# A change to a kernel

A Trainium2 kernel in raw Bass. Each change is traced through the code before it is run; then its result is given, and at the end why.

## The inputs

From the reference program:

~~~python
D_MODEL = 1024
BATCH = 1
SEQ = 1024
DEPTH = 1
CHUNK = 64
N_META = 16
N_HEADS = 8
HEAD_DIM = 64
V_HEAD_DIM = 2 * HEAD_DIM
QK_COLS = N_HEADS * 2 * HEAD_DIM
ATTN_WIDTH = N_HEADS * V_HEAD_DIM
ROPE_DIMS = HEAD_DIM // 4
ROPE_THETA = 500000.0
Q_BLOCK = 128
NEG_INF = -1e30
CONV_WIDTH = D_MODEL
CONV_K = 31
SPLIT_IDX = [QK_COLS, 2 * QK_COLS, 2 * QK_COLS + ATTN_WIDTH,
             2 * QK_COLS + ATTN_WIDTH + 2 * CONV_WIDTH]
IN_COLS = 2 * QK_COLS + ATTN_WIDTH + 2 * CONV_WIDTH + 2 * D_MODEL
PEER_HEADS = 8
PEER_KEYS = 128
PEER_N = PEER_KEYS * PEER_KEYS
PEER_DKEY = 256
PEER_TOPK = 16
PEER_TOKEN_BLOCK = 128
LN_EPS = 1e-5
DEEPNORM_ALPHA = (2 * DEPTH) ** 0.25
DEEPNORM_BETA = (8 * DEPTH) ** -0.25
kernel_name = "hybrid_diffattn_conformer_peer_block"
~~~

The reference program's inputs, by name, type and shape:

~~~text
x: float32 [1, 1024, 1024]
meta: float32 [16, 1024]
ln_in_g: float32 [1024]
ln_in_b: float32 [1024]
w_in: float32 [1, 1024, 7168]
b_in: float32 [1, 7168]
lambda_q1: float32 [1, 64]
lambda_k1: float32 [1, 64]
lambda_q2: float32 [1, 64]
lambda_k2: float32 [1, 64]
subln_g: float32 [1, 128]
w_attn_proj: float32 [1, 1024, 1024]
dw_kernel: float32 [1, 31, 1024]
dw_bias: float32 [1, 1024]
conv_ln_g: float32 [1, 1024]
conv_ln_b: float32 [1, 1024]
w_conv_proj: float32 [1, 1024, 1024]
b_conv_proj: float32 [1, 1024]
w_out: float32 [1, 1024, 1024]
b_out: float32 [1, 1024]
ln1_g: float32 [1, 1024]
ln1_b: float32 [1, 1024]
peer_wq: float32 [1, 1024, 2048]
peer_subkeys: float32 [1, 8, 2, 128, 128]
peer_u: float32 [1, 16384, 1024]
peer_v: float32 [1, 16384, 1024]
ln2_g: float32 [1, 1024]
ln2_b: float32 [1, 1024]
~~~

## The kernel

This version passes the check below. Parts that the changes do not touch are left out, as marked.

~~~python
import math
from contextlib import ExitStack
import concourse.bass as bass
from concourse import mybir
F32 = mybir.dt.float32
F32R = mybir.dt.float32r
BF16 = mybir.dt.bfloat16
U32 = mybir.dt.uint32
ACT = mybir.ActivationFunctionType
ALU = mybir.AluOpType
AX = mybir.AxisListType
ds = bass.ds
P = 128
D = 1024
KD = D // P
T = 1024
TT = T // P
M = 16
L = T + M
CHUNK = 64
HEADS = 8
HD = 64
ROT = HD // 8
TAPS = 31
PAD = TAPS - 1
K = 16
KEYS = 128
# ... lines 28 to 30 left out
GT = 64
# ... lines 32 to 34 left out
LAM_INIT = 0.8 - 0.6 * math.exp(0.0)
BANK = 512
LOWEST = -3.0e38
O_LIMIT = 1.6e18
class Chain:
    def __init__(self, eng, sem, base=0):
        self.eng, self.sem, self.base, self.n = eng, sem, base, 0
    def mark(self, ins):
        ins.then_inc(self.sem, 1)
        self.n += 1
        return self.base + self.n
    def then(self, ins, apart=False):
        self.eng.wait_ge(self.sem, self.mark(ins))
        if apart:
            self.eng.nop(nofuse=True)
class Map:
    def __init__(self, nc, at=0):
        self.nc, self.at = nc, at
    def take(self, name, shape, dt=F32):
        n = 2 if dt == BF16 else 4
        for s in shape[1:]:
            n *= s
        h = self.nc.alloc_sbuf_tensor_at(name, shape, dt, offset=self.at)
        self.at += (n + 31) // 32 * 32
        return h
def row(ap, n=P):
    return ap.rearrange("(o d) -> o d", o=1).to_broadcast([n, ap.shape[0]])
def matmul3(nc, out, ws, xs, n):
    for a in range(n):
        for j, (w, x) in enumerate(((ws[0], xs[0]), (ws[0], xs[1]), (ws[1], xs[0]))):
            ins = nc.tensor.matmul(out, w(a), x(a), start=(a == 0 and j == 0), stop=(a == n - 1 and j == 2))
    return ins
def norm_in(nc, sem, A, hT, h_dram, identity, at):
# ... lines 68 to 76 left out
    with nc.psum_tensor("ni_tp", [P, 4, BANK], F32) as tp:
# ... lines 78 to 80 left out
        chain = sem("ni_chain")
# ... lines 82 to 95 left out
        with nc.Block() as block:
# ... lines 97 to 119 left out
            def _(dve):
# ... lines 121 to 138 left out
                def low(t, u, n):
                    for f in range(2):
                        ps, hi, lo = half(t, u, f, n)
                        dve.wait_ge(hi_done, t * 2 + f + 1)
                        nc.vector.tensor_tensor(lo, ps, hi.bitcast(F32), ALU.subtract).then_inc(lo_done, 1)
# ... lines 144 to 160 left out
            def _(act):
# ... lines 162 to 164 left out
                def high(t, u, n):
                    for f in range(2):
                        ps, hi, _ = half(t, u, f, n)
                        act.wait_ge(tr_done, t * 2 + f + 1)
                        act.nop(nofuse=True)
                        nc.scalar.activation(hi, ps, ACT.Copy).then_inc(hi_done, 1)
# ... lines 171 to 181 left out
            def _(pe):
# ... lines 183 to 192 left out
                with pe.Fori(0, TT // 2) as i:
                    for u in range(2):
                        turn(i * 2 + u, u, P)
                turn(TT, 0, M)
def mix(nc, sem, A, hT, identity, o_dram, y_dram, at):
    m = Map(nc, at)
    w_raw = m.take("w_raw", [P, KD, 3 * P])
    w_head = [m.take(f"w_head{j}", [P, KD, 3 * P], F32R) for j in range(2)]
    g_raw = m.take("g_raw", [P, KD, 2 * P])
    w_glu = [m.take(f"w_glu{j}", [P, KD, 2 * P], F32R) for j in range(2)]
    b_head = m.take("b_head", [P, 3 * P])
    qkv = m.take("qkv", [P, TT + 1, 3 * P])
    qT = m.take("qT", [P, T])
# ... lines 206 to 212 stand in the diff
    glu_a = m.take("glu_a", [P, L])
    u_pad = m.take("u_pad", [P, PAD + L])
    y_sum = m.take("y_sum", [P, T])
    o_head = m.take("o_head", [P, TT, P])
    cos_t = m.take("cos_t", [P, TT + 1, ROT])
    sin_t = m.take("sin_t", [P, TT + 1, ROT])
    rot = m.take("rot", [P, 4, (TT + 1) * 4 * ROT])
    negmax = m.take("negmax", [P, 4])
    sums = m.take("sums", [P, 4])
    rr = m.take("rr", [P, 2])
    lamv = m.take("lamv", [P, 4, HD])
    lamp = m.take("lamp", [P, 2, HD])
# ... lines 225 to 249 stand in the diff
        s_done, mx_done, ex_done = sem("mx_s_done"), sem("mx_mx"), sem("mx_ex")
        w_done = sem("mx_w_done")
        wt, wt_ev = sem("mx_wt"), sem("mx_wt_ev")
        o_done, o_ev = sem("mx_o_done"), sem("mx_o_ev")
        chain = sem("mx_chain")
        pre = sem("mx_pre")
        lam_e = sem("mx_lam_e")
        init = sem("mx_init")
# ... lines 258 to 320 stand in the diff
                    for b in range(5):
                        bank = OB if b % 2 else TB
                        if b >= 2:
                            pe.wait_ge(tq_ev, h * 5 + b - 1)
                        if b == 4:
                            pe.nop(nofuse=True)
                            ins = nc.tensor.transpose(bank[:, 0:M], qkv[0:M, TT, P:2 * P], identity[0:M, 0:M])
                        else:
                            for c in range(4):
                                ins = nc.tensor.transpose(bank[:, c * P:c * P + P],
# ... lines 331 to 356 stand in the diff
                        pe.wait_ge(o_ev, h * TT + i)
                        for b in range(nbatch[i]):
                            if b:
                                pe.wait_ge(wt_ev, seen + 1)
                            for j in range(4 * b, min(4 * b + 4, i + 1)):
                                ins = nc.tensor.transpose(TB[:, j % 4 * P:j % 4 * P + P],
                                                          mixed[:, j * P:j * P + P], identity[:, :])
                            ins.then_inc(wt, 1)
# ... lines 365 to 401 stand in the diff
                        bank = OB if b % 2 else TB
                        if b == 4:
                            nc.scalar.activation(kT[:, T:L], bank[:, 0:M], ACT.Copy).then_inc(tq_ev, 1)
                        else:
# ... lines 406 to 428 stand in the diff
                        n = min(4, i + 1) * P
# ... lines 430 to 489 stand in the diff
                    tmp = [rot[:, j, :].rearrange("p (t x d) -> p t x d", t=TT + 1, x=4) for j in range(4)]
                    for j, (a, b) in enumerate(((r1, bc[0]), (r2, bc[1]), (r2, bc[0]), (r1, bc[1]))):
                        ins = nc.vector.tensor_tensor(tmp[j], a, b, ALU.mult)
# ... lines 493 to 536 stand in the diff
    sq = m.take("br_sq", [P, 2, TT, P])
    ms = m.take("br_ms", [P, 5, TT * HEADS])
    sub_g = m.take("br_g", [P, 2])
    chan = m.take("br_chan", [P, 2, HEADS])
    ones = m.take("br_ones", [P, P])
    sqc = m.take("br_sqc", [P, 2, T])
    rstd = m.take("br_rstd", [P, T])
    eps = m.take("br_eps", [P, 1])
    with nc.psum_tensor("br_t", [P, 2, BANK], F32) as TB, nc.psum_tensor("br_mean", [P, T], F32) as MEAN, \
            nc.psum_tensor("br_var", [P, T], F32) as VAR:
        y_in = [sem(f"br_y_in{j}") for j in range(4)]
# ... lines 548 to 551 left out
        chain = sem("br_chain")
# ... lines 553 to 561 left out
        tr, tr_ev = sem("br_tr"), sem("br_tr_ev")
        z_done = sem("br_z")
        NH = TT * HEADS
        with nc.Block() as block:
# ... lines 566 to 572 stand in the diff
                sp.dma_start(chan[:, :, :], A["chan"][:, 5:7, :]).then_inc(par_in, 16)
            @block.vector
            def _(dve):
                c = Chain(dve, chain)
                nc.vector.memset(ones[:, :], 1.0 / D).then_inc(ready, 1)
                dve.wait_ge(par_in, 32)
                nc.vector.tensor_scalar(sub_g[:, 1:2], sub_g[:, 0:1], 1.0 - LAM_INIT, None, ALU.mult).then_inc(g8, 1)
                for h in range(HEADS):
                    o = slice(h * TT, h * TT + TT)
# ... lines 582 to 584 left out
                    c.then(nc.vector.tensor_tensor(sq[:, 0, :, :], sq[:, 0, :, :], sq[:, 0, :, :], ALU.mult))
                    c.then(nc.vector.tensor_reduce(ms[:, 0, o], sq[:, 0, :, :], AX.X, ALU.add))
                    dve.wait_ge(small_sq, h + 1)
                    nc.vector.tensor_reduce(ms[:, 3, o], sq[:, 1, :, :], AX.X, ALU.add).then_inc(summed, 1)
# ... lines 589 to 594 left out
                nc.vector.tensor_tensor(ms[:, 1, :], ms[:, 1, :], ms[:, 0, :], ALU.add).then_inc(root, 1)
# ... lines 596 to 600 left out
                for h in range(HEADS):
                    nc.vector.tensor_tensor(yconv[:, h, :], yconv[:, h, :], MEAN[:, :], ALU.subtract).then_inc(cent, 1)
# ... lines 603 to 606 left out
                nc.vector.tensor_tensor(o2, o2, ms[:, 2, :].unsqueeze(2).to_broadcast([P, NH, P]),
                                        ALU.mult).then_inc(o_norm, 1)
                dve.wait_ge(rooted, 2)
                c.then(nc.vector.reciprocal(rstd[:, :], rstd[:, :]))
                for h in range(HEADS):
                    nc.vector.tensor_tensor(yconv[:, h, :], yconv[:, h, :], rstd[:, :], ALU.mult).then_inc(z_done, 1)
# ... lines 613 to 642 left out
            def _(act):
                for h in range(HEADS):
                    act.wait_ge(o_in[h], 16)
                    act.wait_ge(summed, h)
                    nc.scalar.activation(sq[:, 1, :, :], oall[:, h, :, :], ACT.Square,
                                         scale=2.0 ** -70).then_inc(small_sq, 1)
# ... lines 649 to 660 left out
                for h in range(HEADS):
                    for f in range(2):
                        act.wait_ge(tr, n + 1)
                        nc.scalar.activation(oT[:, h, f * BANK:f * BANK + BANK], TB[:, n % 2, :], ACT.Copy,
                                             scale=sub_g[:, 1:2]).then_inc(tr_ev, 1)
                        n += 1
                for h in range(HEADS):
                    act.wait_ge(z_done, h + 1)
                    nc.scalar.activation(yconv[:, h, :], yconv[:, h, :], ACT.Silu, bias=chan[:, 1, h:h + 1],
                                         scale=chan[:, 0, h:h + 1])
# ... lines 671 to 673 left out
def merge(nc, sem, A, hT, oT, zT, m_dram, at):
    m = Map(nc, at)
    g_raw = m.take("mg_g_raw", [P, 2, KD, 2 * P])
# ... lines 677 to 681 left out
    part = m.take("mg_part", [P, 2, 2, BANK])
    done = m.take("mg_done", [P, 2, BANK])
    bias = m.take("mg_bias", [P, 3, HEADS])
    half = m.take("mg_half", [P, 3, HEADS])
    with nc.psum_tensor("mg_ps", [P, 2, 4, BANK], F32) as PS:
        par_in = sem("mg_par")
        w_in = [sem("mg_w_in0"), sem("mg_w_in1")]
        halved = sem("mg_halved")
        gh, gl = sem("mg_gh"), sem("mg_gl")
        gate_pr = sem("mg_gate_pr")
        pr = sem("mg_pr")
        th_done, cd_done = sem("mg_th_done"), sem("mg_cd_done")
# ... lines 694 to 701 left out
                def load(t, u):
                    for dst, name in ((g_raw, "w_gate"), (wa, "w_attn"), (wc, "w_conv")):
                        sp.dma_start(dst[:, u, :, :], A[name][ds(t, 1)].rearrange("o p k c -> (o p) k c")
                                     ).then_inc(w_in[u], 16)
# ... lines 706 to 740 left out
                def high(t, u, i):
                    act.wait_ge(w_in[u], i * 48 + 48)
                    act.wait_ge(gate_pr, t * 2)
                    nc.scalar.activation(wg[0][:, :, :], g_raw[:, u, :, :], ACT.Copy).then_inc(gh, 1)
# ... lines 745 to 779 left out
                def low(t, u):
                    dve.wait_ge(gh, t + 1)
                    nc.vector.tensor_tensor(wg[1][:, :, :], g_raw[:, u, :, :], wg[0][:, :, :].bitcast(F32),
                                            ALU.subtract).then_inc(gl, 1)
# ... lines 784 to 808 left out
def project(nc, sem, A, m_dram, identity, h_dram, h1T, acc_dram, at):
# ... lines 810 to 820 left out
    with nc.psum_tensor("pj_y", [P, 2, D], F32) as Y, nc.psum_tensor("pj_t", [P, 4, BANK], F32) as TB:
        par_in, h_ld = sem("pj_par"), [sem("pj_h_in0"), sem("pj_h_in1")]
        mw_in = [sem(f"pj_mw_in{k}") for k in range(KD)]
        y_done, r_done = sem("pj_y_done"), sem("pj_r_done")
        chain, root, rooted = sem("pj_chain"), sem("pj_root"), sem("pj_rooted")
# ... lines 826 to 880 left out
                def low(t):
                    for f in range(2):
                        ps, hi, lo = half(t, f)
                        dve.wait_ge(hi_done, 2 * t + f + 1)
                        nc.vector.tensor_tensor(lo, ps, hi.bitcast(F32), ALU.subtract).then_inc(lo_done, 1)
# ... lines 886 to 933 left out
    def load(self, sp, A, first, n, slot):
        sp.wait_ge(self.low_made, n)
        sp.dma_start(self.raw[:, slot, :, :], A["u_t"][ds(n + first, 1)].rearrange("o p k e -> (o p) k e")
                     ).then_inc(self.u_in[slot], 16)
    def high(self, act, n, slot, i):
        act.wait_ge(self.u_in[slot], i * 16 + 16)
        act.wait_ge(self.up_done, n * E2 + (0 if self.splits == 2 else E2))
        self.nc.scalar.activation(self.parts[0][:, slot % self.splits, :, :], self.raw[:, slot, :, :],
                                  ACT.Copy).then_inc(self.high_made, 1)
    def low(self, dve, n, slot):
        dve.wait_ge(self.high_made, n + 1)
        x = slot % self.splits
        self.nc.vector.tensor_tensor(self.parts[1][:, x, :, :], self.raw[:, slot, :, :],
                                     self.parts[0][:, x, :, :].bitcast(F32), ALU.subtract).then_inc(self.low_made, 1)
    def up(self, pe, n, slot, first=0, last=E2 * 2 * KD):
# ... lines 949 to 968 left out
        pool.nop(nofuse=True)
        pool.dma_start(a_dram[ds(n + first, 1)].rearrange("o p j t -> (o p) (j t)"),
                       self.coef[:, slot, :, :].rearrange("p j t -> p (j t)")).then_inc(self.stored[slot], 16)
def search(nc, sem, A, h1T, a_dram, identity, picks, at):
# ... lines 973 to 975 left out
    with nc.psum_tensor("se_a", [P, E2, T], F32) as PA, nc.psum_tensor("se_q", [P, 2, BANK], F32) as Q, \
# ... lines 977 to 985 left out
        cv = m.take("se_cv", [P, TT, K])
# ... lines 987 to 1000 left out
        w_in = [sem("se_w_in0"), sem("se_w_in1")]
        wh, wl = sem("se_wh"), sem("se_wl")
        q_done, q_ev, s_done, s_ev = (sem("se_" + x) for x in ("q_done", "q_ev", "s_done", "s_ev"))
        chain = sem("se_chain")
# ... lines 1005 to 1010 left out
                def load(x, u):
                    sp.dma_start(raw[:, u, :, :], A["w_query"][ds(x, 1)].rearrange("o p k c -> (o p) k c")
                                 ).then_inc(w_in[u], 16)
                    sp.dma_start(sub[:, u, :], A["subkeys"][ds(x, 1)].rearrange("o p c -> (o p) c")
                                 ).then_inc(w_in[u], 16)
# ... lines 1016 to 1076 left out
                def high(h, u):
                    act.wait_ge(w_in[u], h * 32 + 32)
                    nc.scalar.activation(wq[0][:, u, :, :], raw[:, u, :, :], ACT.Copy).then_inc(wh, 1)
# ... lines 1080 to 1086 left out
                def exps(h):
                    act.wait_ge(ex, h + 1)
                    nc.scalar.activation(pick[:, 2, :, :], pick[:, 2, :, :], ACT.Exp).then_inc(exd, 1)
# ... lines 1090 to 1135 left out
                def low(x, u):
                    dve.wait_ge(wh, x + 1)
                    nc.vector.tensor_tensor(wq[1][:, u, :, :], raw[:, u, :, :], wq[0][:, u, :, :].bitcast(F32),
                                            ALU.subtract).then_inc(wl, 1)
# ... lines 1140 to 1202 left out
def gates(nc, sem, A, h1T, picks, g_dram, a_dram, at):
    QUADS = GT // 4
    m = Map(nc, at)
    with nc.psum_tensor("gt_a", [P, E2, T], F32) as PA, nc.psum_tensor("gt_ps", [P, 4, BANK], F32) as PS:
# ... lines 1207 to 1211 left out
        part = m.take("gt_part", [P, 3, GT])
        par_in, chain = sem("gt_par"), sem("gt_chain")
# ... lines 1214 to 1291 left out
def experts_ahead(nc, sem, A, acc, g_dram, a_dram, acc_dram, at):
# ... lines 1293 to 1298 left out
    with nc.psum_tensor("ea_f", [P, 4, D], F32) as PF:
        acc_in = sem("ea_acc_in")
        v_in = sem("ea_v_in")
        g_in = [sem("ea_g_in0"), sem("ea_g_in1")]
# ... lines 1303 to 1387 left out
def experts(nc, sem, A, h1T, acc, g_dram, at):
# ... lines 1389 to 1401 left out
    with nc.psum_tensor("ex_a", [P, E2, T], F32) as PA, nc.psum_tensor("ex_f", [P, 2, D], F32) as PF:
        u_in = [sem("ex_u_in0"), sem("ex_u_in1")]
        v_in = [sem("ex_v_in0"), sem("ex_v_in1")]
        g_in = [sem("ex_g_in0"), sem("ex_g_in1")]
# ... lines 1406 to 1413 left out
        with nc.Block() as block:
# ... lines 1415 to 1483 left out
            def _(dve):
# ... lines 1485 to 1491 left out
                def add(s):
# ... lines 1493 to 1495 left out
                def rest(s, u, i):
# ... lines 1497 to 1499 left out
                    nc.vector.tensor_tensor(c4, c4, gate[:, u, :, :, :].rearrange("p g j t -> p j g t"),
                                            ALU.mult).then_inc(gated, 1)
                    dve.wait_ge(vh, s + 1)
                    nc.vector.tensor_tensor(v_lo[:, :, :], v_raw[:, u, :, :], v_hi[:, :, :].bitcast(F32),
                                            ALU.subtract).then_inc(vl, 1)
                    dve.wait_ge(ch, s + 1)
                    nc.vector.tensor_tensor(c_lo[:, :, :], coef[:, :, :], c_hi[:, :, :].bitcast(F32),
                                            ALU.subtract).then_inc(cl, 1)
# ... lines 1508 to 1520 left out
def norm_out(nc, sem, A, acc, out, at):
# ... lines 1522 to 1526 left out
    par_in, chain = sem("no_par"), sem("no_chain")
    root, rooted, ready = sem("no_root"), sem("no_rooted"), sem("no_ready")
    y_out = sem("no_out")
    with nc.Block() as block:
        @block.sync
        def _(sp):
# ... lines 1533 to 1535 left out
            for t in range(TT):
                sp.wait_ge(ready, t + 1)
                sp.dma_start(o[t], acc[:, t, :]).then_inc(y_out, 16)
            sp.wait_ge(y_out, 16 * TT)
        @block.vector
        def _(dve):
            dve.wait_ge(par_in, 32)
            c = Chain(dve, chain)
# ... lines 1544 to 1551 left out
def encoder_block(nc, A, out, stop=None):
    ctx = ExitStack()
    with ctx:
        def sem(name):
            return nc.alloc_semaphore(name=name)
# ... lines 1557 to 1563 stand in the diff
        a_dram = dram("a_dram", [AHEAD, P, E2, T])
        g_dram = dram("g_dram", [P, GROUPS, KEYS, GT])
        W = KD * T * 4
        WL = KD * L * 4
        ident_at, top = 16512, 229344
        at = ident_at + P * 4
        identity = Map(nc, ident_at).take("identity", [P, P])
        hT = [Map(nc, at + j * WL).take(f"hT{j}", [P, KD, L], F32R) for j in range(2)]
        a1 = at + 2 * WL
        oT = Map(nc, a1).take("oT", [P, HEADS, T])
        yconv = Map(nc, a1 + W).take("yconv", [P, HEADS, T])
        h1T = [Map(nc, at + j * W).take(f"h1T{j}", [P, KD, T], F32R) for j in range(2)]
        a2 = at + 2 * W
        acc = Map(nc, a2).take("acc", [P, TT, D])
        picks = Map(nc, top - 3 * T * 4).take("picks", [P, 3, T])
        with nc.cleanup_on_exit():
            norm_in(nc, sem, A, hT, h_dram, identity, a1)
            mix(nc, sem, A, hT, identity, o_dram, y_dram, a1)
        with nc.cleanup_on_exit():
            branch(nc, sem, A, identity, o_dram, y_dram, yconv, oT, a1 + 2 * W)
            merge(nc, sem, A, hT, oT, yconv, m_dram, a1 + 2 * W)
# ... lines 1585 to 1613 left out
        "w_qkv": tiles(w[:, :q3], 3), "w_glu": tiles(w[:, q3:c2], 2), "w_gate": tiles(w[:, c2:], 2),
# ... lines 1615 to 1645 left out
~~~

## The check

Each version is built for the chip and then run in the instruction-level simulator with its race detector on. The run must end, and the outputs must be finite and agree with the reference within bounds. A version can fail by a data race, a semaphore race, a deadlock, NaN or inf, wrong values, a read of memory that it has not written, or a refusal by the build. The simulator fills memory that was never written with NaN and refuses most reads of bytes that still belong to an earlier tile.

## Change 1, to the kernel above

~~~diff
--- before.py
+++ after.py
@@ -206,7 +206,7 @@
     kT = m.take("kT", [P, L])
     prob = m.take("prob", [P, 2, 2, L])
     mixed = m.take("mixed", [P, L])
-    second = m.take("second", [P, L])
+    v_use = m.take("v_use", [P, TT + 1, P])
     mixT = m.take("mixT", [P, T])
     mixTm = m.take("mixTm", [M, P])
     glu_t = m.take("glu_t", [P, L])
@@ -225,25 +225,34 @@
     lam = m.take("lam", [P, 4])
     glu_b = m.take("glu_b", [P, 2, HEADS])
     glu_h = m.take("glu_h", [P, 2, HEADS])
-    taps_w = m.take("taps_w", [P, HEADS + 1, TAPS])
-    taps_b = m.take("taps_b", [P, HEADS + 1])
+    taps_w = m.take("taps_w", [P, HEADS, TAPS])
+    taps_b = m.take("taps_b", [P, HEADS])
     nbatch = [(i + 4) // 4 for i in range(TT)]
     before = [sum(nbatch[:i]) + i for i in range(TT + 1)]
     NB = before[TT]
     DVE_PER = TAPS + 2 * TT + 3 * TT
-    with nc.psum_tensor("mx_s", [P, 2, 3, BANK], F32) as S, nc.psum_tensor("mx_t", [P, BANK], F32) as TB, \
-            nc.psum_tensor("mx_o", [P, BANK], F32) as OB:
+    GLU = [(part, c0, n) for part in (1, 0) for c0, n in ((0, BANK), (BANK, BANK), (T, M))]
+    NG = len(GLU)
+    NP = TT + 1
+    LAST = HEADS - 1
+    def pieces(start, n):
+        out, c = [], start
+        while c < start + n:
+            e = min(start + n, c // BANK * BANK + BANK)
+            out.append((c, e - c))
+            c = e
+        return out
+    with nc.psum_tensor("mx_s", [P, 5 * BANK], F32) as S, nc.psum_tensor("mx_t", [P, BANK], F32) as TB, \
+            nc.psum_tensor("mx_o", [P, BANK], F32) as OB, nc.psum_tensor("mx_p", [P, BANK], F32) as PB:
         tab_in = sem("mx_tables_in")
         w_in, b_in, g_in = sem("mx_w_in"), sem("mx_b_in"), sem("mx_g_in")
         wh, wl = sem("mx_wh"), sem("mx_wl")
         gh, gl = sem("mx_gh"), sem("mx_gl")
         y_done, y_out = sem("mx_y_done"), sem("mx_y_out")
         o_out = sem("mx_o_out")
-        pj = sem("mx_pj")
-        pj_ev = sem("mx_pj_ev")
-        cv = sem("mx_cv")
-        th_done = sem("mx_th")
-        ga_done = sem("mx_ga")
+        pj, pj_ev = sem("mx_pj"), sem("mx_pj_ev")
+        cv, cv_ev = sem("mx_cv"), sem("mx_cv_ev")
+        v_kept = sem("mx_v_kept")
         u_done = sem("mx_u")
         roped = sem("mx_roped")
         tq, tq_ev = sem("mx_tq"), sem("mx_tq_ev")
@@ -258,63 +267,97 @@
         with nc.Block() as block:
             @block.sync
             def _(sp):
+                def load_w(h):
+                    sp.dma_start(w_raw[:, :, :], A["w_qkv"][ds(h, 1)].rearrange("o p k c -> (o p) k c")
+                                 ).then_inc(w_in, 16)
+                def load_g(h):
+                    sp.dma_start(g_raw[:, :, :], A["w_glu"][ds(h, 1)].rearrange("o p k c -> (o p) k c")
+                                 ).then_inc(g_in, 16)
+                def load_bias(h):
+                    sp.dma_start(b_head[:, :], A["b_qkv"][ds(h, 1), :].to_broadcast([P, 3 * P])).then_inc(b_in, 16)
+                load_g(0)
+                load_w(0)
+                load_bias(0)
                 for dst, src in ((cos_t[:, :, :], A["rope_cos"]), (sin_t[:, :, :], A["rope_sin"]),
-                                 (glu_b[:, :, :], A["chan"][:, 0:2, :]), (taps_b[:, 1:HEADS + 1], A["chan"][:, 4, :]),
-                                 (taps_w[:, 1:HEADS + 1, :], A["taps"]),
+                                 (glu_b[:, :, :], A["chan"][:, 0:2, :]), (taps_b[:, :], A["chan"][:, 4, :]),
+                                 (taps_w[:, :, :], A["taps"]),
                                  (lamv[:, 0, :], row(A["lambda_q1"])), (lamv[:, 1, :], row(A["lambda_k1"])),
                                  (lamv[:, 2, :], row(A["lambda_q2"])), (lamv[:, 3, :], row(A["lambda_k2"]))):
                     sp.dma_start(dst, src).then_inc(tab_in, 16)
-                def load(h, n):
-                    sp.wait_ge(wl, n)
-                    sp.dma_start(w_raw[:, :, :], A["w_qkv"][ds(h, 1)].rearrange("o p k c -> (o p) k c")
-                                 ).then_inc(w_in, 16)
-                    sp.wait_ge(gl, n)
-                    sp.dma_start(g_raw[:, :, :], A["w_glu"][ds(h, 1)].rearrange("o p k c -> (o p) k c")
-                                 ).then_inc(g_in, 16)
-                def load_bias(h):
-                    sp.wait_ge(pj_ev, h * (TT + 1))
-                    sp.dma_start(b_head[:, :], A["b_qkv"][ds(h, 1), :].to_broadcast([P, 3 * P])).then_inc(b_in, 16)
-                load(0, 0)
-                load_bias(0)
-                with sp.Fori(0, HEADS - 1) as h:
-                    load(h + 1, h + 1)
+                sp.wait_ge(gl, 1)
+                load_g(1)
+                sp.wait_ge(wl, 1)
+                load_w(1)
+                with sp.Fori(0, HEADS - 2) as h:
+                    sp.wait_ge(pj_ev, h * NP + NP)
                     load_bias(h + 1)
-                load(HEADS - 1, HEADS)
+                    sp.wait_ge(gl, h + 2)
+                    load_g(h + 2)
+                    sp.wait_ge(wl, h + 2)
+                    load_w(h + 2)
+                sp.wait_ge(pj_ev, LAST * NP)
+                load_bias(LAST)
+                sp.wait_ge(gl, HEADS)
+                load_g(LAST)
             @block.gpsimd
             def _(pool):
-                def store_y(h):
+                with pool.Fori(0, HEADS) as h:
                     pool.wait_ge(y_done, h + 1)
                     pool.nop(nofuse=True)
                     pool.dma_start(y_dram[ds(h, 1)].rearrange("o p t -> (o p) t"), y_sum[:, :]).then_inc(y_out, 16)
-                with pool.Fori(0, HEADS) as h:
-                    store_y(h)
                     pool.wait_ge(o_ev, h * TT + TT)
                     pool.nop(nofuse=True)
                     pool.dma_start(o_dram[ds(h, 1)].rearrange("o p t c -> (o p) (t c)"),
                                    o_head[:, :, :].rearrange("p t c -> p (t c)")).then_inc(o_out, 16)
-                store_y(HEADS)
-                pool.wait_ge(y_out, 16 * (HEADS + 1))
+                pool.wait_ge(y_out, 16 * HEADS)
                 pool.wait_ge(o_out, 16 * HEADS)
             @block.tensor
             def _(pe):
-                with pe.Fori(0, HEADS) as h:
-                    pe.wait_ge(wl, h + 1)
-                    pe.wait_ge(ex_done, h * 16)
-                    for t in range(TT + 1):
-                        c0 = t * P + M if t < TT else 0
-                        if t >= 6:
-                            pe.wait_ge(pj_ev, h * (TT + 1) + t - 5)
-                        matmul3(nc, S[:, t % 6 // 3, t % 3, 0:3 * P],
-                                [lambda k, x=x: x[:, k, c0:c0 + P] for x in hT],
-                                [lambda k, x=x: x[:, k, :] for x in w_head], KD).then_inc(pj, 1)
-                    pe.wait_ge(gl, h + 1)
-                    pe.wait_ge(pj_ev, h * (TT + 1) + TT + 1)
-                    for part in (1, 0):
-                        for c0, n in ((0, BANK), (BANK, BANK), (T, M)):
-                            ins = matmul3(nc, S[:, 1 - part, c0 // BANK, 0:n],
-                                          [lambda k, x=x: x[:, k, part * P:part * P + P] for x in w_glu],
-                                          [lambda k, x=x: x[:, k, c0:c0 + n] for x in hT], KD)
-                        ins.then_inc(cv, 1)
+                def glu_unit(g, k, first=False):
+                    part, c0, n = GLU[k]
+                    if k:
+                        pe.wait_ge(cv_ev, g * NG + k)
+                    else:
+                        pe.wait_ge(gl, g + 1)
+                        if not first:
+                            pe.wait_ge(pj_ev, g * NP)
+                    matmul3(nc, PB[:, 0:n], [lambda k, x=x: x[:, k, part * P:part * P + P] for x in w_glu],
+                            [lambda k, x=x: x[:, k, c0:c0 + n] for x in hT], KD).then_inc(cv, 1)
+                def proj_unit(g, t):
+                    if t:
+                        pe.wait_ge(pj_ev, g * NP + t)
+                    else:
+                        pe.wait_ge(wl, g + 1)
+                        pe.wait_ge(cv_ev, g * NG + NG)
+                    c0 = t * P + M if t < TT else 0
+                    matmul3(nc, PB[:, 0:3 * P], [lambda k, x=x: x[:, k, c0:c0 + P] for x in hT],
+                            [lambda k, x=x: x[:, k, :] for x in w_head], KD).then_inc(pj, 1)
+                def scores(h, i):
+                    nfr = (i + 1) * P
+                    for mp in range(2):
+                        r = slice(mp * HD, mp * HD + HD)
+                        if i == 0:
+                            pe.wait_ge(ex_done, h * 16)
+                        elif i < TT - 1:
+                            pe.wait_ge(ex_done, h * 16 + 2 * (i - 1) + mp + 1)
+                        elif mp == 0:
+                            pe.wait_ge(ex_done, h * 16 + 2 * i)
+                        for c, n in pieces(mp * L, nfr):
+                            k0 = c - mp * L
+                            nc.tensor.matmul(S[:, c:c + n], qT[r, i * P:i * P + P], kT[r, k0:k0 + n], start=True,
+                                             stop=True)
+                        c = mp * L + nfr
+                        ins = nc.tensor.matmul(S[:, c:c + M], qT[r, i * P:i * P + P], kT[r, T:L], start=True,
+                                               stop=True)
+                        if i < TT - 1:
+                            ins.then_inc(s_done, 1)
+                        elif mp == 1:
+                            ins.then_inc(s_done, 2)
+                def attend(h, last):
+                    g = h + 1
+                    if not last:
+                        for k in range(3):
+                            glu_unit(g, k)
                     pe.wait_ge(roped, h + 1)
                     pe.wait_ge(wt_ev, h * NB)
                     pe.wait_ge(o_ev, h * TT)
@@ -331,26 +374,14 @@
                                                           qkv[:, b % 2 * 4 + c, b // 2 * P:b // 2 * P + P],
                                                           identity[:, :])
                         ins.then_inc(tq, 1)
-                    def scores(i):
-                        nfr = (i + 1) * P
-                        for mp in range(2):
-                            r = slice(mp * HD, mp * HD + HD)
-                            if i == 0:
-                                pe.wait_ge(ga_done if mp else th_done, h + 1)
-                            else:
-                                pe.wait_ge(ex_done, h * 16 + 2 * (i - 1) + mp + 1)
-                            for c0 in range(0, nfr, BANK):
-                                n = min(BANK, nfr - c0)
-                                nc.tensor.matmul(S[:, mp, c0 // BANK, 0:n], qT[r, i * P:i * P + P],
-                                                 kT[r, c0:c0 + n], start=True, stop=True)
-                            nc.tensor.matmul(S[:, mp, nfr // BANK, nfr % BANK:nfr % BANK + M],
-                                             qT[r, i * P:i * P + P], kT[r, T:L], start=True,
-                                             stop=True).then_inc(s_done, 1)
                     pe.wait_ge(tq_ev, h * 5 + 5)
-                    scores(0)
+                    scores(h, 0)
+                    if not last:
+                        glu_unit(g, 3)
+                    pe.wait_ge(v_kept, h + 1)
                     for i in range(TT):
                         if i + 1 < TT:
-                            scores(i + 1)
+                            scores(h, i + 1)
                         pe.wait_ge(w_done, h * TT + i + 1)
                         seen = h * NB + before[i]
                         pe.wait_ge(wt_ev, seen)
@@ -365,37 +396,71 @@
                             if b == 0:
                                 nc.tensor.transpose(OB[0:M, 3 * P:4 * P], mixed[:, (i + 1) * P:(i + 1) * P + M],
                                                     identity[:, :]).then_inc(wt, 1)
+                                if not last and i == 0:
+                                    glu_unit(g, 4)
+                                elif not last:
+                                    proj_unit(g, i if i == 1 else i + 1)
                         pe.wait_ge(wt_ev, seen + 2)
-                        nc.tensor.matmul(OB[:, 0:P], mixTm[:, :], qkv[0:M, TT, 2 * P:3 * P], start=True, stop=False)
+                        nc.tensor.matmul(OB[:, 0:P], mixTm[:, :], v_use[0:M, TT, :], start=True, stop=False)
                         for j in range(i + 1):
                             if j == 4:
                                 pe.wait_ge(wt_ev, seen + 3)
-                            ins = nc.tensor.matmul(OB[:, 0:P], mixT[:, j * P:j * P + P], qkv[:, j, 2 * P:3 * P],
+                            ins = nc.tensor.matmul(OB[:, 0:P], mixT[:, j * P:j * P + P], v_use[:, j, :],
                                                    start=False, stop=(j == i))
                         ins.then_inc(o_done, 1)
+                        if not last and i == 0:
+                            glu_unit(g, 5)
+                            proj_unit(g, 0)
+                        elif not last and i == 1:
+                            proj_unit(g, 2)
+                for k in range(NG):
+                    glu_unit(0, k, first=True)
+                for t in range(NP):
+                    proj_unit(0, t)
+                with pe.Fori(0, LAST) as h:
+                    attend(h, False)
+                attend(LAST, True)
             @block.scalar
             def _(act):
-                act.wait_ge(pre, 2)
-                nc.scalar.activation(lam[:, 0:2], lam[:, 0:2], ACT.Exp).then_inc(lam_e, 1)
-                act.wait_ge(pre, 3)
-                def high(n):
+                def high_w(n):
                     act.wait_ge(w_in, n * 16 + 16)
-                    act.wait_ge(pj, n * (TT + 1))
+                    act.wait_ge(pj, n * NP)
                     nc.scalar.activation(w_head[0][:, :, :], w_raw[:, :, :], ACT.Copy).then_inc(wh, 1)
+                def high_g(n):
                     act.wait_ge(g_in, n * 16 + 16)
-                    act.wait_ge(cv, n * 2)
+                    act.wait_ge(cv, n * NG)
                     nc.scalar.activation(w_glu[0][:, :, :], g_raw[:, :, :], ACT.Copy).then_inc(gh, 1)
-                high(0)
-                with act.Fori(0, HEADS) as h:
-                    act.wait_ge(u_done, h)
-                    act.wait_ge(cv, h * 2 + 1)
+                def glu_out(g, k):
+                    part, c0, n = GLU[k]
+                    act.wait_ge(cv, g * NG + k + 1)
                     act.nop(nofuse=True)
-                    nc.scalar.activation(glu_t[:, :], S[:, 0, :, :].rearrange("p b c -> p (b c)")[:, 0:L], ACT.Tanh,
-                                         bias=glu_h[:, 1, ds(h, 1)], scale=0.5).then_inc(th_done, 1)
-                    act.wait_ge(cv, h * 2 + 2)
-                    act.nop(nofuse=True)
-                    nc.scalar.activation(glu_a[:, :], S[:, 1, :, :].rearrange("p b c -> p (b c)")[:, 0:L],
-                                         ACT.Identity, bias=glu_h[:, 0, ds(h, 1)], scale=0.5).then_inc(ga_done, 1)
+                    if part:
+                        nc.scalar.activation(glu_t[:, c0:c0 + n], PB[:, 0:n], ACT.Tanh,
+                                             bias=glu_h[:, 1, ds(g, 1)], scale=0.5).then_inc(cv_ev, 1)
+                    else:
+                        nc.scalar.activation(glu_a[:, c0:c0 + n], PB[:, 0:n], ACT.Identity,
+                                             bias=glu_h[:, 0, ds(g, 1)], scale=0.5).then_inc(cv_ev, 1)
+                def exps(h, i):
+                    n = (i + 1) * P + M
+                    act.wait_ge(w_done, h * TT + max(i - 1, 0))
+                    for mp in range(2):
+                        c = i % 2 * 2 + mp
+                        act.wait_ge(mx_done, h * 16 + 2 * i + mp + 1)
+                        nc.scalar.activation(prob[:, i % 2, mp, 0:n], S[:, mp * L:mp * L + n], ACT.Exp,
+                                             bias=negmax[:, c:c + 1],
+                                             accum_out=sums[:, c:c + 1]).then_inc(ex_done, 1)
+                def attend(h, last):
+                    g = h + 1
+                    if not last:
+                        high_w(g)
+                        act.wait_ge(u_done, h + 1)
+                        glu_out(g, 0)
+                    act.wait_ge(pj_ev, h * NP + NP)
+                    act.wait_ge(o_done, h * TT)
+                    nc.scalar.activation(v_use[:, :, :], qkv[:, :, 2 * P:3 * P], ACT.Copy).then_inc(v_kept, 1)
+                    if not last:
+                        glu_out(g, 1)
+                        glu_out(g, 2)
                     act.wait_ge(s_done, h * 16)
                     for b in range(5):
                         act.wait_ge(tq, h * 5 + b + 1)
@@ -406,23 +471,11 @@
                             dst = (kT if b // 2 else qT)[:, b % 2 * BANK:b % 2 * BANK + BANK]
                             nc.scalar.activation(dst, bank[:, :], ACT.Copy,
                                                  scale=1.0 if b // 2 else HD ** -0.5).then_inc(tq_ev, 1)
-                    def exps(i):
-                        n = (i + 1) * P + M
-                        act.wait_ge(w_done, h * TT + max(i - 1, 0))
-                        for mp in range(2):
-                            c = i % 2 * 2 + mp
-                            act.wait_ge(mx_done, h * 16 + 2 * i + mp + 1)
-                            nc.scalar.activation(prob[:, i % 2, mp, 0:n],
-                                                 S[:, mp, :, :].rearrange("p b c -> p (b c)")[:, 0:n], ACT.Exp,
-                                                 bias=negmax[:, c:c + 1],
-                                                 accum_out=sums[:, c:c + 1]).then_inc(ex_done, 1)
-                    exps(0)
+                    exps(h, 0)
+                    if not last:
+                        glu_out(g, 3)
                     act.wait_ge(o_out, h * 16)
                     for i in range(TT):
-                        if i + 1 < TT:
-                            exps(i + 1)
-                        if i == 1:
-                            high(h + 1)
                         act.wait_ge(o_done, h * TT + i)
                         seen = h * NB + before[i]
                         act.wait_ge(wt, seen + 1)
@@ -430,60 +483,71 @@
                         nc.scalar.activation(mixT[:, 0:n], TB[:, 0:n], ACT.Copy).then_inc(wt_ev, 1)
                         act.wait_ge(wt, seen + 2)
                         nc.scalar.activation(mixTm[:, :], OB[0:M, 3 * P:4 * P], ACT.Copy).then_inc(wt_ev, 1)
+                        if i + 1 < TT:
+                            exps(h, i + 1)
                         if nbatch[i] == 2:
                             act.wait_ge(wt, seen + 3)
                             n = (i - 3) * P
                             nc.scalar.activation(mixT[:, BANK:BANK + n], TB[:, 0:n], ACT.Copy).then_inc(wt_ev, 1)
+                        if not last and i == 0:
+                            glu_out(g, 4)
                         act.wait_ge(o_done, h * TT + i + 1)
                         nc.scalar.activation(o_head[:, i, :], OB[:, 0:P], ACT.Copy).then_inc(o_ev, 1)
+                        if not last and i == 0:
+                            glu_out(g, 5)
+                        if not last and i == 2:
+                            high_g(g + 1)
+                high_g(0)
+                high_w(0)
+                act.wait_ge(pre, 2)
+                nc.scalar.activation(lam[:, 0:2], lam[:, 0:2], ACT.Exp).then_inc(lam_e, 1)
+                act.wait_ge(pre, 3)
+                for k in range(NG):
+                    glu_out(0, k)
+                high_g(1)
+                with act.Fori(0, LAST) as h:
+                    attend(h, False)
+                attend(LAST, True)
             @block.vector
             def _(dve):
-                nc.vector.memset(qkv[:, TT, :], 0.0).then_inc(init, 1)
-                nc.vector.memset(u_pad[:, :], 0.0).then_inc(init, 1)
-                nc.vector.memset(taps_w[:, 0, :], 0.0).then_inc(init, 1)
-                nc.vector.memset(taps_b[:, 0:1], 0.0).then_inc(init, 1)
-                dve.wait_ge(init, 4)
-                dve.wait_ge(tab_in, 9 * 16)
-                c0 = Chain(dve, sem("mx_lam_chain"))
-                c0.then(nc.vector.tensor_tensor(lamp[:, :, :], lamv[:, 0:4:2, :], lamv[:, 1:4:2, :], ALU.mult))
-                nc.vector.tensor_reduce(lam[:, 0:2], lamp[:, :, :], AX.X, ALU.add).then_inc(pre, 2)
-                nc.vector.tensor_scalar(glu_h[:, :, :], glu_b[:, :, :], 0.5, None, ALU.mult).then_inc(pre, 1)
-                dve.wait_ge(lam_e, 1)
-                c0.then(nc.vector.tensor_tensor(lam[:, 2:3], lam[:, 0:1], lam[:, 1:2], ALU.subtract))
-                c0.then(nc.vector.tensor_scalar(lam[:, 3:4], lam[:, 2:3], LAM_INIT, None, ALU.add))
-                def low(n):
+                def low_w(n):
                     dve.wait_ge(wh, n + 1)
                     nc.vector.tensor_tensor(w_head[1][:, :, :], w_raw[:, :, :], w_head[0][:, :, :].bitcast(F32),
                                             ALU.subtract).then_inc(wl, 1)
+                def low_g(n):
                     dve.wait_ge(gh, n + 1)
                     nc.vector.tensor_tensor(w_glu[1][:, :, :], g_raw[:, :, :], w_glu[0][:, :, :].bitcast(F32),
                                             ALU.subtract).then_inc(gl, 1)
-                def tap(c, place, k):
+                def proj_out(g, t):
+                    n = P if t < TT else M
+                    dve.wait_ge(pj, g * NP + t + 1)
+                    nc.vector.tensor_tensor(qkv[0:n, t, :], PB[0:n, 0:3 * P], b_head[0:n, :],
+                                            ALU.add).then_inc(pj_ev, 1)
+                def tap(c, h, k):
                     if k == 0:
-                        dve.wait_ge(y_out, place * 16)
-                        c.then(nc.vector.tensor_scalar(y_sum[:, :], u_pad[:, M:M + T], taps_w[:, ds(place, 1), 0],
-                                                       taps_b[:, ds(place, 1)], ALU.mult, ALU.add))
+                        dve.wait_ge(u_done, h + 1)
+                        dve.wait_ge(y_out, h * 16)
+                        c.then(nc.vector.tensor_scalar(y_sum[:, :], u_pad[:, M:M + T], taps_w[:, ds(h, 1), 0],
+                                                       taps_b[:, ds(h, 1)], ALU.mult, ALU.add))
+                        return
+                    ins = nc.vector.scalar_tensor_tensor(y_sum[:, :], u_pad[:, M + k:M + k + T],
+                                                         taps_w[:, ds(h, 1), k], y_sum[:, :], ALU.mult, ALU.add)
+                    if k == TAPS - 1:
+                        ins.then_inc(y_done, 1)
                     else:
-                        ins = nc.vector.scalar_tensor_tensor(y_sum[:, :], u_pad[:, M + k:M + k + T],
-                                                             taps_w[:, ds(place, 1), k], y_sum[:, :], ALU.mult,
-                                                             ALU.add)
-                        if k == TAPS - 1:
-                            ins.then_inc(y_done, 1)
-                        else:
-                            c.then(ins)
-                low(0)
-                with dve.Fori(0, HEADS) as h:
+                        c.then(ins)
+                def maxes(c, h, i):
+                    nfr = (i + 1) * P
+                    for mp in range(2):
+                        dve.wait_ge(s_done, h * 16 + 2 * i + mp + 1)
+                        s = S[:, mp * L:mp * L + nfr + M]
+                        c.then(nc.vector.memset(s[0:CHUNK, nfr - CHUNK:nfr], -1e30))
+                        q = i % 2 * 2 + mp
+                        nc.vector.tensor_reduce(negmax[:, q:q + 1], s, AX.X, ALU.max, negate=True).then_inc(mx_done, 1)
+                def attend(h, last):
+                    g = h + 1
                     c = Chain(dve, chain, h * DVE_PER)
-                    dve.wait_ge(b_in, h * 16 + 16)
-                    dve.wait_ge(o_done, h * TT)
-                    for t in range(TT + 1):
-                        n = P if t < TT else M
-                        dve.wait_ge(pj, h * (TT + 1) + t + 1)
-                        nc.vector.tensor_tensor(qkv[0:n, t, :], S[0:n, t % 6 // 3, t % 3, 0:3 * P], b_head[0:n, :],
-                                                ALU.add).then_inc(pj_ev, 1)
-                        for k in range(3 * t, 3 * t + 3):
-                            tap(c, h, k)
-                    dve.wait_ge(pj_ev, h * (TT + 1) + TT + 1)
+                    dve.wait_ge(pj_ev, h * NP + NP)
                     qk = qkv[:, :, 0:2 * P].rearrange("p t (x d) -> p t x d", d=HD)
                     r1, r2 = qk[:, :, :, 0:ROT], qk[:, :, :, ROT:2 * ROT]
                     bc = [x[:, :, :].unsqueeze(2).to_broadcast([P, TT + 1, 4, ROT]) for x in (cos_t, sin_t)]
@@ -493,44 +557,66 @@
                     c.then(ins)
                     nc.vector.tensor_tensor(r1, tmp[0], tmp[1], ALU.subtract)
                     nc.vector.tensor_tensor(r2, tmp[2], tmp[3], ALU.add).then_inc(roped, 1)
-                    for k in range(3 * TT + 3, TAPS):
-                        tap(c, h, k)
-                    dve.wait_ge(y_done, h + 1)
-                    dve.wait_ge(th_done, h + 1)
-                    dve.wait_ge(ga_done, h + 1)
+                    dve.wait_ge(cv_ev, h * NG + NG)
+                    dve.wait_ge(y_done, h)
                     nc.vector.scalar_tensor_tensor(u_pad[:, PAD:PAD + L], glu_t[:, :], 1.0, glu_a[:, :],
                                                    ALU.add, ALU.mult).then_inc(u_done, 1)
-                    def maxes(i):
-                        nfr = (i + 1) * P
-                        for mp in range(2):
-                            dve.wait_ge(s_done, h * 16 + 2 * i + mp + 1)
-                            s = S[:, mp, :, :].rearrange("p b c -> p (b c)")
-                            c.then(nc.vector.memset(s[0:CHUNK, nfr - CHUNK:nfr], -1e30))
-                            q = i % 2 * 2 + mp
-                            nc.vector.tensor_reduce(negmax[:, q:q + 1], s[:, 0:nfr + M], AX.X, ALU.max,
-                                                    negate=True).then_inc(mx_done, 1)
-                    maxes(0)
+                    if not last:
+                        low_w(g)
+                    k = 3
+                    for j in range(k):
+                        tap(c, h, j)
+                    maxes(c, h, 0)
                     for i in range(TT):
-                        if i == 2:
-                            low(h + 1)
-                        if i + 1 < TT:
-                            maxes(i + 1)
                         n = (i + 1) * P + M
                         q = i % 2 * 2
                         dve.wait_ge(w_done, h * TT + i)
                         dve.wait_ge(ex_done, h * 16 + 2 * i + 2)
                         c.then(nc.vector.reciprocal(rr[:, :], sums[:, q:q + 2]))
                         c.then(nc.vector.tensor_tensor(rr[:, 1:2], rr[:, 1:2], lam[:, 3:4], ALU.mult))
-                        c.then(nc.vector.tensor_scalar(second[:, 0:n], prob[:, i % 2, 1, 0:n], rr[:, 1:2], None,
-                                                       ALU.mult))
+                        second = prob[:, i % 2, 1, 0:n]
+                        c.then(nc.vector.tensor_scalar(second, second, rr[:, 1:2], None, ALU.mult))
                         dve.wait_ge(wt, h * NB + before[i])
                         nc.vector.scalar_tensor_tensor(mixed[:, 0:n], prob[:, i % 2, 0, 0:n], rr[:, 0:1],
-                                                       second[:, 0:n], ALU.mult, ALU.subtract).then_inc(w_done, 1)
-                    assert c.n == DVE_PER, c.n
-                dve.wait_ge(u_done, HEADS)
-                c = Chain(dve, chain, HEADS * DVE_PER)
-                for k in range(TAPS):
-                    tap(c, HEADS, k)
+                                                       second, ALU.mult, ALU.subtract).then_inc(w_done, 1)
+                        if not last and i == 1:
+                            dve.wait_ge(tq, h * 5 + 5)
+                            dve.wait_ge(v_kept, h + 1)
+                            dve.wait_ge(b_in, g * 16 + 16)
+                            proj_out(g, 0)
+                        if not last and i == 2:
+                            proj_out(g, 2)
+                        if i + 1 < TT:
+                            maxes(c, h, i + 1)
+                        more = (TAPS - k) // (TT - i)
+                        for j in range(k, k + more):
+                            tap(c, h, j)
+                        k += more
+                        if not last and i >= 1:
+                            proj_out(g, i if i == 1 else i + 1)
+                        if not last and i == 3:
+                            low_g(g + 1)
+                    assert k == TAPS and c.n == DVE_PER, (k, c.n)
+                nc.vector.memset(qkv[:, TT, :], 0.0).then_inc(init, 1)
+                nc.vector.memset(u_pad[:, :], 0.0).then_inc(init, 1)
+                dve.wait_ge(init, 2)
+                low_g(0)
+                low_w(0)
+                dve.wait_ge(tab_in, 9 * 16)
+                c0 = Chain(dve, sem("mx_lam_chain"))
+                c0.then(nc.vector.tensor_tensor(lamp[:, :, :], lamv[:, 0:4:2, :], lamv[:, 1:4:2, :], ALU.mult))
+                nc.vector.tensor_reduce(lam[:, 0:2], lamp[:, :, :], AX.X, ALU.add).then_inc(pre, 2)
+                nc.vector.tensor_scalar(glu_h[:, :, :], glu_b[:, :, :], 0.5, None, ALU.mult).then_inc(pre, 1)
+                dve.wait_ge(lam_e, 1)
+                c0.then(nc.vector.tensor_tensor(lam[:, 2:3], lam[:, 0:1], lam[:, 1:2], ALU.subtract))
+                c0.then(nc.vector.tensor_scalar(lam[:, 3:4], lam[:, 2:3], LAM_INIT, None, ALU.add))
+                dve.wait_ge(b_in, 16)
+                for t in range(NP):
+                    proj_out(0, t)
+                low_g(1)
+                with dve.Fori(0, LAST) as h:
+                    attend(h, False)
+                attend(LAST, True)
 def branch(nc, sem, A, identity, o_dram, y_dram, yconv, oT, at):
     m = Map(nc, at)
     oall = m.take("oall", [P, HEADS, TT, P])
@@ -566,7 +652,7 @@
             @block.sync
             def _(sp):
                 for h in range(HEADS):
-                    sp.dma_start(yconv[:, h, :], y_dram[h + 1]).then_inc(y_in[h % 4], 16)
+                    sp.dma_start(yconv[:, h, :], y_dram[h]).then_inc(y_in[h % 4], 16)
                 for h in range(HEADS):
                     sp.dma_start(oall[:, h, :, :], o_dram[h]).then_inc(o_in[h], 16)
                 sp.dma_start(sub_g[:, 0:1], A["subln_col"]).then_inc(par_in, 16)
@@ -1557,7 +1643,7 @@
         def dram(name, shape):
             return nc.dram_tensor(name, shape, F32, kind="Internal").ap()
         h_dram = dram("h_dram", [TT, P, D])
-        y_dram = dram("y_dram", [HEADS + 1, P, T])
+        y_dram = dram("y_dram", [HEADS, P, T])
         o_dram = dram("o_dram", [HEADS, P, TT, P])
         m_dram = dram("m_dram", [KD, P, T])
         acc_dram = dram("acc_dram", [TT, P, D])
~~~

### Trace

1. Hunks, in order.
- `second` goes; `v_use` [P,9,P] arrives; `taps_w`, `taps_b` lose a row.
- PSUM: `S` becomes flat with 5 banks, `PB` is a new bank; `GLU`, `NG`=6, `NP`=9, `LAST`=7; `cv_ev`, `v_kept` replace `th_done`, `ga_done`.
- SP: loads reordered and split. Pool: 8 stores of `y_sum`.
- PE: `glu_unit`, `proj_unit` into `PB`; `scores` at `mp * L`; output matmuls read `v_use`; head g = h+1 is prepared inside `attend(h)`.
- ACT: `high_w`, `high_g`, `glu_out`, the `v_use` copy, `exps` moved.
- DVE: `low_w`, `low_g`, `proj_out`, taps spread, `second` in place.
- `branch` reads `y_dram[h]`; `y_dram` has 8 rows.

2. PSUM space and banks. 5+1+1+1 = 8 banks. mp 1 starts at column 1040; the highest end is 1040+1024+16 = 2080 ≤ 2560. `pieces` cuts at 512. The meta write starts at `mp*L+nfr`: 1168, 1296, 1424, 1552, … 2064; modulo 512 these are 16 plus a multiple of 128, at most 400, so 16 columns never cross. mp 0 reaches bank 2 (1024:1040) only at i=7. There mp 0 waits `ex_done` h*16+14, both exps of tile 6, and the last matmul adds 2 to `s_done`, so DVE starts after both maps; the Trainium skill, "TensorE: Matmul & The Clock Gate", states matmuls end in program order. Can DVE and ACT meet in bank 2 at i=7? In `maxes(c,h,7)`, mp 0's reduce raises `mx_done` to h*16+15. ACT's exp mp 0 then reads `S[:, 0:1040]`, which includes bank 2 columns 1024:1040, all partitions. Meanwhile DVE's mp 1 passes `s_done` h*16+16 at once, memsets columns 2000:2064 (banks 3 and 4), and reduces `S[:, 1040:2080]`, banks 2 to 4. Nothing makes that reduce wait for the exp, nor the exp for `mx_done` h*16+16. The Trainium skill, "PSUM — Partial Sum Buffer", states that a ScalarE read with a VectorE read on one bank × quadrant collides even on disjoint columns. In the old layout each map had its own three banks. This conflict is open at tile 7 of head 0.

3. The next head after i=7. `scores(h+1,0)` waits `ex_done` (h+1)*16, both exps done. For i<7, mp 0 writes banks 0–1 after exp mp 0 of tile i−1, while mp 1's readers stay in banks 2–3 (end 1040+896+16 = 1952). Tile 6 mp 0 ends at 912. These are disjoint.

4. `PB` order. Prologue: `glu_unit(0,k)` waits `cv_ev` k, `proj_unit(0,0)` waits `cv_ev` 6, `proj_unit(0,t)` waits `pj_ev` t. In `attend(0)`: `glu_unit(1,0)` waits `pj_ev` 9. Units: glu 0–2, 3, 4, 5, proj 0 at i=0, proj 1, 2 at i=1, proj 3…8 at i=2…7. DVE evacuates 0 and 1 at i=1, 2 and 3 at i=2, 4…8 at i=3…7: nine. Each writer waits on the preceding evacuation.

5. Deadlock trace, h=0. PE `glu_unit(1,0)` needs `gl` 2: `low_g(1)` follows `high_g(1)`, which needs `g_in` 32 and `cv` 6; both come. ACT `high_w(1)` needs `w_in` 32 (SP after `wl` 1) and `pj` 9. `u_done` 1 follows rope and `cv_ev` 6. ACT then does glu_out 0, `v_use`, glu_out 1, 2, transposes; PE matches. DVE `low_w(1)`, tap 0 with `y_out` 0, `maxes(0)`. ACT exps(0), glu_out 3. i=0: PE `scores(1)` needs `ex_done` 1, 2; `w_done` 1; transposes; glu 4 needs `cv_ev` 10, given. ACT `exps(1)` needs `maxes(1)`, which DVE issues after `w_done` 1. glu_out 4, then `o_done` 1, glu 5, glu_out 5, proj 0 (`wl` 2). DVE i=1 needs `ex_done` 4, `wt` before[1]=2, and `b_in` 32, which SP issues after `pj_ev` 9. PE i=1: `scores(2)`, `w_done` 2, proj 1 waits `pj_ev` 10 from `proj_out(1,0)`. DVE `maxes(2)`, `proj_out(1,1)`. PE's `wt_ev` seen+2 comes before `exps(2)`. proj 2 follows; DVE i=2 needs `ex_done` 6, then `proj_out(1,2)`, `maxes(3)`: PE issues `scores(3)` after proj 2, needing `ex_done` 5, 6. No cycle. i=4: ACT runs `exps(5)` before the third copy; `scores(5)` is issued before the transposes and `maxes(5)` precedes `proj_out(1,5)`. PE's batch 1 comes after proj 5, which waits `pj_ev` 14 from DVE i=3. It resolves. `high_g(2)` at i=2 needs `g_in` 48, loaded after `gl` 2; `high_g(8)` at h=6 needs `g_in` 144: loads are 0, 1, six in the loop, and the last, nine in all. `w_in`: eight loads, `high_w(7)` needs 128.

6. Chain count. Taps give 30, rope 1, memsets 16, softmax 24: 71 = 31+16+24. Spread: k=3, then 28//8=3, 25//7=3, 22//6=3, 19//5=3, 16//4=4, 4, 4, 4, ending at 31. The assert holds.

7. `qkv`. `proj_out(g,0)` overwrites it after `tq` h*5+5 and `v_kept` h+1; rope precedes the transposes. The `v_use` copy waits `pj_ev` and `o_done` h*8; rows 16: of tile 8 come from the memset, closed by `init` 2 ahead of `pj_ev`. Rope touches other columns. `b_head` reload waits `pj_ev` (h+1)*9.

8. GLU and conv. `glu_out(g,0)` waits `u_done` h+1, covering `glu_t` and `glu_a`. The `u_pad` write waits `cv_ev` h*6+6 and `y_done` h; tap 0 waits `u_done` h+1 and `y_out` h*16. `y_out` needs Pool past `o_ev` h*8, which needs no later DVE work. Weights: `high_w(g)` waits `pj` g*9 before `low_w(g)`; `w_raw` reloads wait `wl`. `taps_w` index h matches `y_dram[h]`.

9. Softmax buffers. `exps(h,i+1)` overwrites `prob` slot (i+1)%2 after `w_done` h*8+i, tile i−1's combine, which follows the in-place scale by chain. `negmax` reuse: `maxes(i+1)` follows `s_done` and DVE's `ex_done` 2i+2 wait. `mixed` waits `wt` before[i]. Removing `exps` from ahead drops no wait on `mixT`: `o_done` h*8+i stays.

10. `s_done` by 2. It jumps from h*16+14 to h*16+16; waits at 15 and 16 are met by the same instruction, which alone raises it. SBUF growth: `v_use` 4608 B against `second` 4160 B, small.

11. Weighing. Counts, waits and indices close. The open item is step 2: at tile 7 ACT's exp of map 0 and DVE's reduce of map 1 both read bank 2 with no semaphore between them. It is a read against a read on disjoint columns, which the skill counts as a collision; whether the detector flags such a pair is not stated by the Trainium skill. The forecast is a PSUM bank conflict at head 0, tile 7, with a pass as the alternative.

Verdict before the run: it fails with a data race (chance of passing: 42 in 100).

### Result

The version failed with a data race.

~~~text
PsumBankConflict: PSUM bank conflict (core 0): PE WRITE(mx_s) and the earlier PE WRITE(mx_s) both use PSUM bank 2, partitions 0-31, and nothing orders them: the earlier instruction is PE instruction #853 and engine PE is only synchronized with PE instructions through #843. PSUM collision: two Tensor Engine matmuls from different row tiles (stationary operands at SBUF partitions 0 and 64, tiling mode 64x128) write the same PSUM bank quadrant (partitions 0-127 and 0-127) without ordering. The PE array runs different row tiles of one tiling mode concurrently; on trn2 this is NRT error 1004 (PSUM_COLLISION) at 4 or more fp32 columns per matmul and silently wrong sums at 1-2 columns.
Prior Instruction I-1596 :  PE Matmult out=[dt.float32@mx_s_set+1024:[[2560, 128], [1, 16]]] in=[dt.float32@kT_513_set+1024:[[1040, 64], [1, 16]], dt.float32@qT_512_set+896:[[1024, 64], [1, 128]]] start_tensor_calc=True stop_tensor_calc=True tile_size=(64, 128) tile_position=(0, 0) 
Current Instruction I-1597 :  PE Matmult out=[dt.float32@mx_s_set+1040:[[2560, 128], [1, 496]]] in=[dt.float32@kT_513_set+66560:[[1040, 64], [1, 496]], dt.float32@qT_512_set+66432:[[1024, 64], [1, 128]]] start_tensor_calc=True stop_tensor_calc=True tile_size=(64, 128) tile_position=(64, 0) 
~~~

## Trying a fix

The message names two PE writes to bank 2 of `mx_s`: the prior one from partitions 0-63 into columns 1024:1040, the current one from partition 64 into 1040:1536. In `scores(h, 7)`, `nfr` is 1024, so map 0's meta matmul ends in bank 2 and map 1, moved to `mp * L` = 1040, starts there. Only map 0 waits, on `ex_done`, so different row tiles run unordered. The flat `S` indexing set it off. Two contiguous maps of 1040 columns cannot avoid a shared bank within five, so a repair that keeps their operands at SBUF partitions 0 and 64 must order them. In this repair PE waits for map 0's `s_done`, and DVE starts neither map before PE ends both. The same slip lets ACT's exp of map 0 meet DVE's reduce of map 1 in bank 2, so ACT waits for both maxima.

~~~diff
--- before.py
+++ after.py
@@ -343,4 +343,6 @@
                         elif mp == 0:
                             pe.wait_ge(ex_done, h * 16 + 2 * i)
+                        else:
+                            pe.wait_ge(s_done, h * 16 + 2 * i + 1)
                         for c, n in pieces(mp * L, nfr):
                             k0 = c - mp * L
@@ -350,8 +352,5 @@
                         ins = nc.tensor.matmul(S[:, c:c + M], qT[r, i * P:i * P + P], kT[r, T:L], start=True,
                                                stop=True)
-                        if i < TT - 1:
-                            ins.then_inc(s_done, 1)
-                        elif mp == 1:
-                            ins.then_inc(s_done, 2)
+                        ins.then_inc(s_done, 1)
                 def attend(h, last):
                     g = h + 1
@@ -446,5 +445,5 @@
                     for mp in range(2):
                         c = i % 2 * 2 + mp
-                        act.wait_ge(mx_done, h * 16 + 2 * i + mp + 1)
+                        act.wait_ge(mx_done, h * 16 + 2 * i + (mp + 1 if i < TT - 1 else 2))
                         nc.scalar.activation(prob[:, i % 2, mp, 0:n], S[:, mp * L:mp * L + n], ACT.Exp,
                                              bias=negmax[:, c:c + 1],
@@ -540,5 +539,5 @@
                     nfr = (i + 1) * P
                     for mp in range(2):
-                        dve.wait_ge(s_done, h * 16 + 2 * i + mp + 1)
+                        dve.wait_ge(s_done, h * 16 + 2 * i + (mp + 1 if i < TT - 1 else 2))
                         s = S[:, mp * L:mp * L + nfr + M]
                         c.then(nc.vector.memset(s[0:CHUNK, nfr - CHUNK:nfr], -1e30))
~~~

At tile 7 PE finishes map 0 before map 1 writes bank 2, DVE waits for count h*16+16, and ACT waits for both reduces. `s_done` still rises by 16 a head, PE waits only on its own earlier matmul, and DVE's two maxima need nothing from ACT's exps of that tile, so no cycle arises. Other tiles keep the maps in separate banks. The main risk is a later fault, after tile 7 or in the loop, that the first one hid. Chance of passing: 82 in 100.

The patched version passed the check.

The run confirms that the `s_done` wait between the maps removes the reported conflict, and the check finds no other fault. DVE's wait for count h*16+16 keeps the order that the increment by 2 gave before. The patched version was not run on a chip. The ACT wait on `mx_done` was not tested alone, so it is not proven. The patch cures the fault. At tile 7 it gives up overlap between the two maps' matmuls, and between map 0's exp and map 1's reduce.

## Why change 1 failed

The rule comes from the message and from the Trainium skill, "PSUM — Partial Sum Buffer": two TensorE writes from different row tiles of one tiling mode into one bank × quadrant collide, and software must order them. In the kernel before the change `S[:, mp, ...]` gave each map three banks of its own. By the skill page such an overlap on a chip raises error 1004 at 4 or more columns per matmul.

The trace in hindsight. The outcome was reached by a different pair. Step 2 decided it: it found bank 2 shared at i=7 but blamed ACT's exp against DVE's reduce, and used program order of matmuls only for DVE's start, never testing the two maps' writes as different row tiles. That read pair is real in the code; the patched version orders it, and neither run shows it. Step 2's "16 plus a multiple of 128, at most 400" holds. Step 11 is false where it says "Counts, waits and indices close": at tile 7 the wait between map 0's and map 1's matmuls was missing. Step 8's `o_ev` h*8, read for `y_out` h*16, is one head too many: that count needs Pool past `o_ev` (h-1)*8, and the step's conclusion stands. Whether the detector flags read against read stays unsettled.

To carry over. When a PSUM layout is packed so that two outputs share a bank × quadrant, check every pair of matmuls into it of one tiling mode whose stationary operands start at different SBUF partitions: program order does not separate different row tiles of one tiling mode, a wait on a completion semaphore or an explicit drain does. Check the readers on two engines for the same bank × quadrant too.
